# A change to a kernel

A Trainium2 kernel in raw Bass. Each change is traced through the code before it is run; then its result is given, and at the end why.

## The inputs

From the reference program:

~~~python
D_MODEL = 1024
BATCH = 1
SEQ = 256
DEPTH = 2
HEAD_DIM = 64
GRID_W = 64
Q_BLOCK = 128
EPS = 1e-6
NEG_BIG = -1e30
F_MIN = 1e-6
A_HEADS = 6
A_KV_HEADS = 2
ROPE_THETA = 10000.0
B_HEADS = 4
B_KEY_DIM = 64
B_CHUNK = 64
C_HEADS = 6
C_KV_HEADS = 2
C_BRANCHES = ((128, 1), (512, 4), (2048, 16))
D_FF = 2816
CONV_W = 3
A_W = A_HEADS * HEAD_DIM
B_W = B_HEADS * HEAD_DIM
B_K = B_HEADS * B_KEY_DIM
C_W = C_HEADS * HEAD_DIM
MIX_W = A_W + B_W + C_W
SPLITS = (A_W, A_KV_HEADS * HEAD_DIM, A_KV_HEADS * HEAD_DIM,
          B_K, B_K, B_K, B_W, B_W,
          C_W, C_KV_HEADS * HEAD_DIM, C_KV_HEADS * HEAD_DIM)
IN_W = sum(SPLITS)
CONV_CH = 512
CONV_K = 3
FOX_HEADS = 8
FOX_WIDTH = FOX_HEADS * HEAD_DIM
EVEN_IN = 3 * CONV_CH + 3 * FOX_WIDTH + FOX_HEADS
NSA_GROUPS = 4
NSA_HPG = 4
NSA_HEADS = NSA_GROUPS * NSA_HPG
NSA_WIDTH = NSA_HEADS * HEAD_DIM
NSA_KV = NSA_GROUPS * HEAD_DIM
CMP_LEN = 32
CMP_STRIDE = 16
SLC_LEN = 64
SLC_TOPN = 16
WINDOW = 512
SLC_QCHUNK = 16
def setup_inputs(seed=0):
    out = dict(first_inputs(seed))
    for name, value in second_inputs(seed + 1).items():
        if name != "x":
            out[name + "_2"] = value
    return out
def setup_inputs(seed=0):
    import zlib
    import numpy as np
    out = dict(_drawn_inputs(seed))
    spreads = {}
    factors = {'norm_g': 4.089,
     'a_q_norm': 8.0,
     'a_k_norm': 8.0,
     'b_out_norm': 8.0,
     'c_q_norm': 8.0,
     'c_k_norm': 8.0,
     'conv_b': 5.767,
     'ada_b_2': 5.015,
     'norm_g_2': 2.739,
     'even_q_g_2': 56.248,
     'even_k_g_2': 56.525,
     'odd_b_gate_2': 64.0,
     'odd_q_g_2': 47.817,
     'odd_k_g_2': 43.206,
     'odd_cmp_pos_2': 50.295,
     'rel_table_2': 26.28,
     'even_b_f_2': 30.912,
     'odd_cmp_w1_2': 3.312,
     'odd_cmp_w2_2': 2.738,
     'peer_w_q_2': 3.102,
     'peer_keys_2': 3.149,
     'peer_u_2': 3.807,
     'peer_v_2': 3.122}
    for name, (base, spread) in spreads.items():
        noise = np.random.default_rng([zlib.crc32(name.encode()), seed]).standard_normal(out[name].shape)
        drawn = base * np.exp(spread * noise) if base else spread * noise
        out[name] = jnp.asarray(drawn.astype(out[name].dtype))
    for name, factor in factors.items():
        out[name] = (out[name] * factor).astype(out[name].dtype)
    return out
~~~

## The kernel

This version passes the check below. Parts that the changes do not touch are left out, as marked.

~~~python
import math
from contextlib import ExitStack
import numpy as np
import concourse.bass as bass
from concourse import mybir
F32 = mybir.dt.float32
BF16 = mybir.dt.bfloat16
U32 = mybir.dt.uint32
ALU = mybir.AluOpType
ACT = mybir.ActivationFunctionType
AX = mybir.AxisListType
P = 128
# ... lines 13 to 15 left out
DC = D // P
TT = T // P
DEPTH = 2
# ... lines 19 to 21 left out
FF = 2816
FC = FF // P
# ... lines 24 to 26 left out
RING = 8
# ... lines 28 to 33 left out
U_IN, U_OUT, U_UP, U_DOWN = 22, DC, 2 * FC, FC
U_LAYER = U_IN + U_OUT + U_UP + U_DOWN
U_FOX = 25 + DC
# ... lines 37 to 39 left out
B_PEER = (B_FOX + U_FOX + U_PQ, B_FOX + U_FOX + U_PQ + 2 * NK + U_NSA + U_PQ)
# ... lines 41 to 43 left out
NG = NK // RING
# ... lines 45 to 47 left out
NS = sum(n for _, n in SETS)
ND = T - NS
SET_ROWS = [PH * TOPK * n // P for _, n in SETS]
NR = sum(SET_ROWS)
# ... lines 52 to 54 left out
def columns():
    at, n = {}, 0
    for l in range(DEPTH):
        for name, k in (("ng1", DC), ("ng2", DC), ("cw0", 2 * FC), ("cw1", 2 * FC), ("cw2", 2 * FC), ("cb", 2 * FC),
# ... lines 59 to 67 left out
        at[name] = n
# ... lines 69 to 144 left out
def lay_out(x):
# ... lines 146 to 193 left out
    for l in range(DEPTH):
# ... lines 195 to 202 left out
        assert len(tiles) == U_IN
# ... lines 204 to 209 left out
        for i in range(FC):
            for s in (i, FC + i):
                units.append(tile_unit(wu[:, s * P:(s + 1) * P]))
        blocks = g["w_down"][l].reshape(FC, P, DC, P).transpose(2, 0, 1, 3).reshape(FC, 8, P, P)
        units += list(blocks.transpose(0, 2, 1, 3).reshape(FC, P, UNIT))
# ... lines 215 to 260 left out
def build(nc, io, out):
    ctx = ExitStack()
    with ctx:
# ... lines 264 to 269 left out
        ring = sb("ring", [P, RING, DC, P])
# ... lines 271 to 288 left out
        def place(*shape):
# ... lines 290 to 292 left out
            assert top[0] <= 128 * T, top[0]
# ... lines 294 to 323 left out
        assert top[0] <= after_levels
# ... lines 325 to 340 left out
        zT = place(FC, T)
# ... lines 342 to 347 left out
        assert len(ada_first) == 16
# ... lines 349 to 376 left out
        assert top[0] <= common
        acts = arena[:, 0:NK * ND].rearrange("p (j t) -> p j t", t=ND)
        acts_g = arena[:, 0:NK * ND].rearrange("p (g k t) -> p g k t", k=RING, t=ND)
# ... lines 380 to 399 left out
        assert top[0] <= NK * ND
# ... lines 401 to 428 left out
        NATT = 12
# ... lines 430 to 436 left out
        for l in range(DEPTH):
# ... lines 438 to 451 left out
            plan(("up", l), FC)
# ... lines 453 to 458 left out
        plan(("attF",), 8)
        plan(("foxout",), 3)
        plan_halves(5)
        for k in range(4):
            plan(("pq", 0), 1, k)
            if k:
                plan(("ps", 0), 1, k - 1)
        plan(("ps", 0), 5, 3)
        plan(("norm", 6), 1)
        beside = {3: [("kc", 1, 0), ("vc", 2, 0)], 4: [("statK", 1, 0)], 6: [("statN", 4, 0)], 8: [("statN", 2, 4)],
                  10: [("cs", 2, 0)], 9: [("ct", 1, 0)]}
        for k in NSA_ORDER:
            plan(("cmp",) if k == "w1" else ("nin",), 2 if k == "w1" else 1, 0 if k == "w1" else k)
            for name, n, first in beside.get(k, ()):
                plan((name,), n, first)
        plan(("attN",), 16)
        plan(("nsaout",), 3)
        plan_halves(7)
        for k in range(4):
            plan(("pq", 1), 1, k)
            if k:
                plan(("ps", 1), 1, k - 1)
        plan(("ps", 1), 5, 3)
        bank_of = lambda *j: banks[job[j] % 4]
        filled = lambda *j: (sem(f"filled{job[j] % 4}"), job[j] // 4 + 1)
        freed = lambda *j: (sem(f"freed{job[j] % 4}"), job[j] // 4 + 1)
        class Unit:
            def __init__(self, q, kz, v, bias, out, gate=None, forget=None, pre=None, first=True, last=True):
                self.q, self.kz, self.v, self.bias, self.out = q, kz, v, bias, out
                self.gate, self.forget, self.pre, self.first, self.last = gate, forget, pre, first, last
        window = lambda t: slice(P - P * t, P - P * t + T)
        def units_of(l):
            us = []
            for q, kz, v, al, o in ((rawA, kzA, vA, None, 0), (rawC, kzC, vC, alibi, 5)):
                for p in range(3):
                    for t in range(TT):
                        b = None if al is None else al[:, p::3, window(t)]
                        us.append(Unit(q[:, p, t * P:(t + 1) * P], kz, v, b, mixT[:, o + p, t * P:(t + 1) * P]))
            return us
        def fox_units():
            return [Unit(rawF[:, c, t * P:(t + 1) * P], kzF[:, c], vF[:, c],
                         causal[:, P - P * t:2 * P].unsqueeze(1).broadcast_to([P, 2, P * (t + 1)]),
                         mixT[:, 4 + c, t * P:(t + 1) * P], forget=(2 * c, 2 * c + 1))
                    for c in range(4) for t in range(TT)]
        def nsa_units():
            us = []
            for c in range(8):
                g2, j = c // 4, c % 4
                for t in range(TT):
                    for br in range(2):
                        at = (8 * g2 + j) * 3 + 1 + br
                        us.append(Unit(rawQ[:, c, t * P:(t + 1) * P], kzN[:, br, g2], vN[:, br, g2],
                                       bias[:, 2 * c:2 * c + 2, :] if t else bias[:, 2 * c:2 * c + 2, P:T],
                                       mixT[:, c, t * P:(t + 1) * P], gate=gates[:, t, at:at + 13:12],
                                       pre=(Vc[:, g2, j], pcT[:, t, g2]) if br == 0 else None,
                                       first=br == 0, last=br == 1))
            return us
        keys_of = lambda un: un.bias.shape[-1] if un.bias is not None else T
        A0, F0, N0 = 0, DEPTH * NATT, DEPTH * NATT + 8
        N_ATT = N0 + 32
        all_units = [un for l in range(DEPTH) for un in units_of(l)] + fox_units() + nsa_units()
        biased = [un.bias is not None for un in all_units]
        def scores_read(u):
# ... lines 522 to 531 stand in the diff
        HALVED = (1, 2, 3, 4, 5, 7)
        half_of = lambda t: slice(t * P, (t + 1) * P)
        PACED = EARLY_DOTS + 2 * GATES * 23 // 32 + 3
        dots_at = lambda step: EARLY_DOTS + step * 23 // 32
        row_set = lambda k: 0 if k < SET_ROWS[0] else 1
        ex = ctx.enter_context(nc.Block())
        def counter(eng, chain):
            n = {}
            def seq(ins, signal=chain, value=None):
                if value is None:
                    n[signal] = n.get(signal, 0) + 1
                    ins.then_inc(sem(signal), 1)
                    eng.wait_ge(sem(signal), n[signal])
                else:
                    ins.then_inc(signal, 1)
                    eng.wait_ge(signal, value)
            return seq
        @ex.sync
        def _(sp):
            sp.dma_start(crow[:, 0], io["c_rows"][:, 0]).then_inc(sem("c_in"), 16)
            sp.dma_start(params[:, :], io["params"]).then_inc(sem("params_in"), 16)
            ada_n = [0]
            def load_ada(k):
                for _ in range(min(k, EARLY - ada_n[0])):
                    n = ada_n[0]
                    if n >= 16 + ADA_RING:
                        sp.wait_ge(sem("ada_used"), n - ADA_RING + 1)
                    elif n >= 16:
                        sp.wait_ge(sem("ada_used"), 16)
                    arrived = sem(f"ada_first{n // 2}") if n < 16 else sem(f"ada_in{n % ADA_RING}")
                    sp.dma_start(ada_slot(n), io["ada"][n // ADA, n % ADA]).then_inc(arrived, 16)
                    ada_n[0] += 1
            def load_unit(src, u):
                if u >= RING:
                    sp.wait_ge(sem("units_used"), u - RING + 1)
                sp.dma_start(ring[:, u % RING].rearrange("p c n -> p (c n)"), src)\
                    .then_inc(sem(f"unit_in{u % RING}"), 16)
            load_ada(4)
            sp.dma_start(xT[:, :, :], io["xT_in"]).then_inc(sem("x_in"), 16)
            sp.dma_start(consts[:, 0:FIRST], io["consts"][:, 0:FIRST]).then_inc(sem("ones_in"), 16)
            load_ada(12)
            for l in range(DEPTH):
                turns = iter(ADA_TURNS[l][1:])
                for k in range(U_LAYER):
                    load_unit(io["stream_first"][l * U_LAYER + k], l * U_LAYER + k)
                    if l == 0 and k == 1:
                        sp.dma_start(consts[:, FIRST:N_CONST], io["consts"][:, FIRST:]).then_inc(sem("consts_in"), 16)
                    if l == 0 and k == RING - 1:
                        sp.dma_start(mixc, io["mixer_consts"]).then_inc(sem("mixc_in"), 16)
                    if l == 0 and k == RING:
# ... lines 582 to 593 stand in the diff
            def load_experts(p):
                for side in range(2):
                    base = B_PEER[p] + side * NK
                    groups = io[("peer_u", "peer_v")[side]][p].rearrange("(g k) p n -> g k p n", k=RING)
                    with sp.Fori(0, NG) as g:
                        for k in range(RING):
                            sp.wait_ge(sem("units_used"), g * RING + (base + k - RING + 1))
                            sp.dma_start(ring[:, (base + k) % RING].rearrange("p (o c) n -> p o (c n)", o=1),
                                         groups[bass.ds(g, 1), k].rearrange("o p n -> p o n"))\
                                .then_inc(sem(f"unit_in{(base + k) % RING}"), 16)
            sp.dma_start(keysb[:, :], io["small"][:, 2 * P:4 * P]).then_inc(sem("keys_in"), 16)
# ... lines 605 to 611 stand in the diff
                load_unit(io["stream_nsa"][k], B_NSA + k)
                if k == 6:
                    sp.wait_ge(sem("sums_y"), 1)
                    sp.dma_start(bias.rearrange("p h k -> p (h k)"), io["rel"]).then_inc(sem("rel_in"), 16)
                    sp.dma_start(keysb[:, :], io["small"][:, 4 * P:6 * P]).then_inc(sem("keys_in"), 16)
            load_experts(1)
            for k in range(4):
                sp.wait_ge(sem("x_ready"), 4 * 7 + k + 1)
                sp.dma_start(out[:, 2 * k:2 * k + 2], xT[:, 2 * k:2 * k + 2]).then_inc(sem("out_written"), 16)
            sp.wait_ge(sem("out_written"), 4 * 16)
        @ex.tensor
        def _(pe):
            state = {"unit": -1, "pending": 0, "held": 0}
            def mm(o, lhsT, rhs, start=True, stop=True, signal=None, **kw):
                ins = nc.tensor.matmul(o, lhsT, rhs, start=start, stop=stop, **kw)
                if signal is not None:
                    ins.then_inc(signal, 1)
                elif state["pending"]:
                    ins.then_inc(sem("units_used"), 1)
                    state["pending"] -= 1
            def next_unit(hold=False):
                if hold:
                    state["held"] += 1
                elif state["unit"] >= 0:
                    state["pending"] += 1 + state["held"]
                    state["held"] = 0
                state["unit"] += 1
                u = state["unit"]
                pe.wait_ge(sem(f"unit_in{u % RING}"), 16 * (u // RING + 1))
                return ring[:, u % RING]
            def open_job(*j):
                if job[j] >= 4:
                    pe.wait_ge(freed(*j)[0], freed(*j)[1] - 1)
                return bank_of(*j)
            def norm_stat(o):
                b = open_job("norm", o, 0)
                for c in range(DC):
                    if c % 2 == 0:
                        pe.wait_ge(sem("sq_ready"), 4 * o + c // 2 + 1)
                    mm(b[:, 0:T], ones, sq[:, c], c == 0, c == DC - 1, filled("norm", o, 0)[0] if c == DC - 1 else None)
            def norm_part(o, t, chunks):
                b = open_job("norm", o, t) if 0 in chunks else bank_of("norm", o, t)
                for c in chunks:
                    if t == 0 and c == 6:
                        pe.wait_ge(sem("sq_half"), HALVED.index(o) + 1)
                    elif c % 2 == 0:
                        pe.wait_ge(sem("sq_ready"), 4 * o + c // 2 + 1)
                    mm(b[:, 0:P], ones, sq[:, c, half_of(t)], c == 0, c == DC - 1,
                       None if c < DC - 1 else filled("norm", o, t)[0])
            def last_tiles(o, src):
                w = [next_unit(), next_unit(hold=True)]
                for t in range(TT):
                    b = open_job("half", o, t)
                    for k in range(2):
                        for c in range(DC):
                            mm(b[:, k * P:(k + 1) * P], w[k][:, c], src[:, c, half_of(t)], c == 0, c == DC - 1,
                               filled("half", o, t)[0] if k and c == DC - 1 else None)
                        if t and not k:
                            norm_part(o, 0, (6, 7))
                    norm_part(o, t, range(6))
            def first_tiles(j, o):
# ... lines 673 to 723 left out
            def attention(name, us, u0, beside={}):
                n, jobs = len(us), 0
                for step in range(n + 4):
                    if step in beside:
                        beside[step]()
                    if step < n:
                        u, un = u0 + step, us[step]
                        nk = keys_of(un)
                        if u >= 2:
                            pe.wait_ge(*scores_read(u - 2))
                        for hh in range(2):
                            f = un.forget is not None
                            mm(S(u)[:, hh, 0:nk], un.q, un.kz[:, hh, 0:nk], stop=not f,
                               signal=sem("scores_filled") if hh and not f else None)
                            if f:
                                mm(S(u)[:, hh, 0:nk], sel8[:, un.forget[hh]], cum[:, 0:nk], start=False,
                                   signal=sem("scores_filled") if hh else None)
                    if 0 <= step - 3 < n:
                        u, un = u0 + step - 3, us[step - 3]
                        nc_ = keys_of(un) // P
                        pe.wait_ge(sem("probs_ready"), 2 * (u + 1))
                        if u >= 2:
                            pe.wait_ge(sem("pt_ready"), u - 1)
                        for hh in range(2):
                            for c in range(nc_):
                                ins = nc.tensor.transpose(PTb(u)[:, hh, c], pr[:, u % 4, hh, c * P:(c + 1) * P], ident)
                                if hh and c == nc_ - 1:
                                    ins.then_inc(sem("pt_filled"), 1)
                    if 0 <= step - 4 < n:
                        u, un = u0 + step - 4, us[step - 4]
                        nc_ = keys_of(un) // P
                        pe.wait_ge(sem("pt_ready"), u + 1)
                        if un.first:
                            j = (*name, jobs)
                            jobs += 1
                            ob = open_job(*j)
                        if un.pre is not None:
                            mm(ob[:, 0:P], un.pre[0], un.pre[1], True, False)
                        for hh in range(2):
                            for c in range(nc_):
                                end = hh and c == nc_ - 1
                                mm(ob[:, 0:P], un.v[:, c, hh], pt[:, u % 2, hh, c],
                                   un.first and un.pre is None and hh + c == 0, bool(end) and un.last,
                                   None if not end else filled(*j)[0] if un.last else sem("pv_mid"))
            pe.wait_ge(sem("ones_in"), 16)
            for l in range(DEPTH):
# ... lines 770 to 811 left out
                attention(("att", l), units_of(l), l * NATT,
# ... lines 813 to 822 left out
                for k in range(1, FC):
# ... lines 824 to 827 left out
                for k in range(3):
                    b = open_job("down", l, k)
                    for j in range(2):
                        for c in range(FC):
                            at = (2 * k + j) * FC + c
                            if at % 8 == 0:
                                w = next_unit()
                            if k == 0 and j == 0:
                                pe.wait_ge(sem("z_ready"), l * FC + c + 1)
                            mm(b[:, j * T:(j + 1) * T], w[:, at % 8], zT[:, c], c == 0, c == FC - 1,
                               filled("down", l, k)[0] if j and c == FC - 1 else None)
                o = 2 * l + 2
                halves = [open_job("half", o, t) for t in range(TT)]
                for c in range(FC):
                    at = 6 * FC + c
                    if at % 8 == 0:
                        w = next_unit()
                    for t in range(TT):
                        mm(halves[t][:, 0:P], w[:, at % 8], zT[:, c, half_of(t)], c == 0, c == FC - 1)
                blocks = []
                for t in range(TT):
                    for c in range(FC):
                        at = 7 * FC + c
# ... lines 851 to 854 left out
                        mm(halves[t][:, P:2 * P], blocks[c], zT[:, c, half_of(t)], c == 0, c == FC - 1,
                           filled("half", o, t)[0] if c == FC - 1 else None)
# ... lines 857 to 877 left out
            def experts(p):
# ... lines 879 to 894 left out
                gate_at = {k * RING // GPG: k for k in range(2 * GPG)}
                def inputs(g0, g1, gates, beside={}):
                    n = 2 if gates else 1
                    with pe.Fori(0, (g1 - g0) // n) as g:
                        for k in range(n * RING):
                            u = base + g0 * RING + k
# ... lines 901 to 904 left out
                            pe.wait_ge(sem(f"unit_in{u % RING}"), g * (16 * n) + 16 * (u // RING + 1))
                            if k % 2 == 0:
                                pe.wait_ge(sem("act_freed"), g * (4 * n) + ((p * NG + g0) * 4 + k // 2 + 1))
                            for c in range(DC):
                                ins = nc.tensor.matmul(banks[k // 2 % 4][:, (k % 2) * ND:(k % 2 + 1) * ND],
                                                       ring[:, u % RING, c], hT[:, c, NS:T], start=c == 0, stop=c == DC - 1)
# ... lines 911 to 945 left out
                def outputs(g0, g1, gates):
                    n = 2 if gates else 1
                    a = acts[:, g0 * RING:g1 * RING].rearrange("p (g k) t -> p g k t", k=n * RING)
                    with pe.Fori(0, (g1 - g0) // n) as g:
                        for k in range(n * RING):
                            u = base2 + g0 * RING + k
                            if gates and k in gate_at:
                                gates_of(1, g, gate_at[k])
                            pe.wait_ge(sem(f"unit_in{u % RING}"), g * (16 * n) + 16 * (u // RING + 1))
                            for c in range(DC):
                                ins = nc.tensor.matmul(lev[c // 4][:, (c % 4) * T + NS:(c % 4 + 1) * T], ring[:, u % RING, c],
# ... lines 957 to 963 left out
                def add_rows(i):
                    t0, n = SETS[i]
                    pe.wait_ge(sem("rows_used"), p * NR + sum(SET_ROWS[:i + 1]))
# ... lines 967 to 980 left out
            for k in FOX_ORDER[1:]:
# ... lines 982 to 985 left out
                elif k == 12:
# ... lines 987 to 997 left out
            attention(("attF",), fox_units(), F0)
            mixed = {4 + c: [freed("attF", 2 * c + t) for t in range(TT)] for c in range(4)}
            mixed[0] = [(sem("conv_out"), 1)]
            for k in range(3):
                b = open_job("foxout", k)
                tile_T(b, 0, mixT, None, before={} if k else mixed)
                tile_T(b, 1, mixT, filled("foxout", k)[0])
# ... lines 1005 to 1056 left out
            for k in NSA_ORDER:
# ... lines 1058 to 1064 left out
                elif k == 10:
# ... lines 1066 to 1071 left out
                elif k == 4:
                    stat_of_compressed()
                elif k == 6:
                    stats(0, 4, 1)
                elif k == 8:
                    stats(4, 6, 2)
                elif k == 10:
# ... lines 1079 to 1084 left out
            attention(("attN",), nsa_units(), N0)
# ... lines 1086 to 1094 left out
        def _(act):
# ... lines 1096 to 1163 left out
            def attention(name, us, u0, beside={}):
                n, jobs = len(us), 0
                ends = []
                mids = 0
                for un in us:
                    if un.last:
                        ends.append(filled(*name, jobs))
                        jobs += 1
                    else:
                        mids += 1
                        ends.append((sem("pv_mid"), mids))
                for step in range(n + 3):
                    if step in beside:
                        beside[step]()
                    if step < n:
                        u, nk = u0 + step, keys_of(us[step])
                        if not biased[u]:
                            wait(sem("max_ready"), u + 1 - sum(biased[:u]))
                        if u >= 4:
                            wait(sem("pt_filled"), u - 3)
                        for hh in range(2):
                            if biased[u]:
                                wait(sem("scores_read"), 2 * sum(biased[:u]) + hh + 1)
                                A(pr[:, u % 4, hh, 0:nk], sc[:, u % 2, hh, 0:nk], ACT.Exp, bias=nmax[:, u % 4, hh:hh + 1], scale=-1.0,
                                  accum_out=sums[:, u % 4, hh:hh + 1]).then_inc(sem("exp_ready"), 1)
                            else:
                                A(pr[:, u % 4, hh, 0:nk], S(u)[:, hh, 0:nk], ACT.Exp, bias=nmax[:, u % 4, hh:hh + 1],
                                  accum_out=sums[:, u % 4, hh:hh + 1]).then_inc(sem("exp_ready"), 1)
                    if 0 <= step - 3 < n:
                        u = u0 + step - 3
                        nc_ = keys_of(us[step - 3]) // P
                        wait(sem("pt_filled"), u + 1)
                        if step - 3 >= 2:
                            wait(*ends[step - 5])
                        A(pt[:, u % 2, :, 0:nc_], PTb(u)[:, :, 0:nc_], ACT.Copy).then_inc(sem("pt_ready"), 1)
# ... lines 1199 to 1284 left out
            for l in range(DEPTH):
# ... lines 1286 to 1296 left out
                for k in range(4, 11):
                    if k < 6:
                        drain(rawA[:, 2 * (k - 4):2 * (k - 4) + 2], "in", l, k)
                    elif k < 8:
                        drain(rawC[:, 2 * (k - 6):2 * (k - 6) + 2], "in", l, k)
                    elif k == 8:
# ... lines 1303 to 1310 left out
                    elif k == 9:
# ... lines 1312 to 1349 left out
                attention(("att", l), units_of(l), l * NATT, {4: outputs_B, NATT: prepare_B, NATT + 1: finish_B})
                A(gB, gB, ACT.Silu).then_inc(sem("gate_silu"), 1)
                norm(2 * l + 1)
                for k in range(FC):
                    wait(*filled("up", l, k))
                    g = l * FC + k
                    if g >= 4:
                        wait(sem("z_ready"), g - 3)
                    for hh in range(2):
                        n = hh * FC + k
# ... lines 1360 to 1367 left out
                gp = l * FC + FC - 1
                wait(*freed("up", l, FC - 1))
# ... lines 1370 to 1378 left out
            for k in FOX_ORDER:
# ... lines 1380 to 1384 left out
                elif k < 4:
                    A(prod[:, 2 * k - 4:2 * k - 2], pair(b), ACT.Copy).then_inc(freed("fin", k)[0], 1)
                elif 6 <= k < 10:
# ... lines 1388 to 1391 left out
                elif k == 12:
# ... lines 1393 to 1396 left out
                elif k >= 10:
# ... lines 1398 to 1405 left out
            attention(("attF",), fox_units(), F0)
# ... lines 1407 to 1414 left out
            for k in NSA_ORDER:
# ... lines 1416 to 1440 left out
                elif k < 6:
                    A(rawQ[:, 2 * k - 4:2 * k - 2], pair(b), ACT.Copy).then_inc(freed("nin", k)[0], 1)
                elif k < 8:
# ... lines 1444 to 1456 left out
                elif k == 4:
# ... lines 1458 to 1460 left out
                elif k == 5:
                    wait(*freed("nin", 5))
                    A(sq, rawQ, ACT.Square).then_inc(sem("sqN"), 1)
                elif k == 6:
# ... lines 1465 to 1468 left out
                elif k == 7:
                    wait(*freed("nin", 7))
                    A(sq[:, 0:4], rawK.rearrange("p a c t -> p (a c) t"), ACT.Square).then_inc(sem("sqN"), 1)
                elif k == 8:
# ... lines 1473 to 1479 left out
            attention(("attN",), nsa_units(), N0)
# ... lines 1481 to 1483 left out
        def _(pool):
            G = nc.gpsimd
            seq = counter(pool, "pool_chain")
            def attention(name, us, u0):
                for k in range(len(us)):
                    u = u0 + k
                    nk = keys_of(us[k])
                    pool.wait_ge(sem("rinv_ready"), u + 1)
                    for hh in range(2):
                        x = pr[:, u % 4, hh, 0:nk]
                        G.tensor_scalar(x, x, rinv[:, u % 4, hh:hh + 1], 1.0, ALU.mult, ALU.mult).then_inc(sem("probs_ready"), 1)
# ... lines 1495 to 1498 left out
            for l in range(DEPTH):
                attention(("att", l), units_of(l), l * NATT)
                for k in range(FC):
                    g = l * FC + k
                    pool.wait_ge(sem("a_silu"), g + 1)
                    G.tensor_tensor(zT[:, k], sa[:, g % 2], cv[:, g % 4, 1], ALU.mult).then_inc(sem("z_ready"), 1)
            attention(("attF",), fox_units(), F0)
# ... lines 1506 to 1518 left out
            attention(("attN",), nsa_units(), N0)
            fetch_rows(1)
        @ex.vector
        def _(dve):
# ... lines 1523 to 1527 left out
            def do_ada(k):
                for _ in range(min(k, EARLY - ada_n[0])):
                    n = ada_n[0]
                    if n < 16:
                        wait(sem(f"ada_first{n // 2}"), 32)
                    else:
                        wait(sem(f"ada_in{n % ADA_RING}"), 16 * ((n - 16) // ADA_RING + 1))
                    if n == DEPTH * ADA:
                        wait(sem("c_silu"), 2)
                    l, ch = n // ADA, n % ADA
                    seq(V.tensor_tensor_reduce(out=junk, in0=ada_slot(n), in1=crow[:, l // DEPTH], scale=1.0,
                                               scalar=0.0, op0=ALU.mult, op1=ALU.add,
                                               accum_out=mod[:, l, ch // DC, ch % DC:ch % DC + 1]), "ada_used")
                    ada_n[0] += 1
            def mods(l, a, b):
                m = mod[:, l, a:b]
                seq(V.tensor_tensor(m, m, col("bada", l, a * DC, (b - a) * DC).rearrange("p (a c) -> p a c", c=DC), ALU.add))
                for w in range(2):
                    if a <= 3 * w + 1 < b:
                        g = col(f"ng{w + 1}", l, 0, DC) if l < DEPTH else col("png", None, ((l - DEPTH) * 2 + w) * DC, DC)
                        seq(V.tensor_scalar(gscale[:, l, w], mod[:, l, 3 * w + 1], 1.0, None, ALU.add))
                        seq(V.tensor_tensor(gscale[:, l, w], gscale[:, l, w], g, ALU.mult))
# ... lines 1550 to 1559 left out
            def residual(o, name, l, which, beside=(0, 0, 0, 0), late=None):
                def add(b, k, of, w, signal):
                    for j in range(2):
                        c = 2 * k + j
                        V.scalar_tensor_tensor(out=xT[:, c, of], in0=b[:, j * w:(j + 1) * w],
                                               scalar=mod[:, l, which, c:c + 1], in1=xT[:, c, of],
                                               op0=ALU.mult, op1=ALU.add).then_inc(signal[0] if j else sem("x_half"), 1)
                    wait(*signal)
                def add_half(t):
                    wait(*filled("half", o, t))
                    add(bank_of("half", o, t), 3, half_of(t), P, freed("half", o, t))
                def scale(t, c, signal):
                    V.scalar_tensor_tensor(out=hT[:, c, half_of(t)], in0=xT[:, c, half_of(t)],
                                           scalar=gscale[:, o // 2, o % 2, c:c + 1], in1=rstd[:, half_of(t)],
                                           op0=ALU.mult, op1=ALU.mult).then_inc(sem(signal), 1)
                for k in range(3):
                    do_ada(beside[k])
                    wait(*filled(*name, k))
                    add(bank_of(*name, k), k, slice(0, T), T, freed(*name, k))
                    dve.sem_inc(sem("x_ready"), 1)
                do_ada(beside[3])
                if late:
                    late()
                add_half(0)
                wait(*freed("norm", o, 0))
                seq(V.reciprocal(rstd[:, half_of(0)], std[:, half_of(0)]))
                for c in range(DC):
                    scale(0, c, "half_scaled")
                    if c == 1:
                        add_half(1)
                        dve.sem_inc(sem("x_ready"), 1)
                wait(*freed("norm", o, 1))
                seq(V.reciprocal(rstd[:, half_of(1)], std[:, half_of(1)]))
                for c in range(DC):
                    scale(1, c, "h_scaled")
            def attention(name, us, u0, projections=None, beside={}):
                n, jobs = len(us), 0
                projections = projections or [0] * n
                for step in range(n + 5):
                    if step in beside:
                        beside[step]()
                    if step < n:
                        u = u0 + step
                        b, nk = us[step].bias, keys_of(us[step])
                        do_ada(projections[step])
                        wait(sem("scores_filled"), u + 1)
                        if u >= 2:
                            wait(sem("exp_ready"), 2 * (u - 1))
                        if b is None:
                            seq(V.tensor_reduce(nmax[:, u % 4], S(u)[:, :, 0:nk], AX.X, ALU.max, negate=True), "max_ready")
                        else:
                            for hh in range(2):
                                seq(V.tensor_tensor_reduce(out=sc[:, u % 2, hh, 0:nk], in0=S(u)[:, hh, 0:nk], in1=b[:, hh], scale=-1.0,
                                                           scalar=3e38, op0=ALU.add, op1=ALU.min,
                                                           accum_out=nmax[:, u % 4, hh:hh + 1]), "scores_read")
                    if 0 <= step - 1 < n:
                        u = u0 + step - 1
                        wait(sem("exp_ready"), 2 * (u + 1))
                        if u >= 4:
                            wait(sem("probs_ready"), 2 * (u - 3))
                        gate = us[step - 1].gate
                        if gate is None:
                            seq(V.reciprocal(rinv[:, u % 4], sums[:, u % 4]), "rinv_ready")
                        else:
                            seq(V.reciprocal(rinv[:, u % 4], sums[:, u % 4]))
                            seq(V.tensor_tensor(rinv[:, u % 4], rinv[:, u % 4], gate, ALU.mult), "rinv_ready")
                    if 0 <= step - 5 < n and us[step - 5].last:
                        j = (*name, jobs)
                        jobs += 1
                        wait(*filled(*j))
                        seq(V.tensor_copy(us[step - 5].out, bank_of(*j)[:, 0:P]), *freed(*j))
# ... lines 1631 to 1646 left out
            do_ada(14)
            invert_std(0)
            do_ada(2)
            mods(0, 0, 2)
            for l in range(DEPTH):
# ... lines 1652 to 1708 left out
                for step in range(NLEV + 2):
# ... lines 1710 to 1715 left out
                    if step == 1:
                        do_ada(ADA_LEVELS[l])
# ... lines 1718 to 1744 left out
                attention(("att", l), units_of(l), l * NATT, ADA_UNITS[l],
                          {0: lambda: roots_C(3), 1: lambda: roots_C(0), 2: lambda: roots_C(1), 3: lambda: roots_C(2), 4: norm_C, NATT + 2: lambda: roots_B(0), NATT + 3: lambda: roots_B(1)})
                norm_B()
                if l == 0:
                    mods(0, 2, 3)
                residual(2 * l + 1, ("out", l), l, 2, ADA_OUT[l], None if l else lambda: mods(0, 3, 5))
                for k in range(FC):
                    g = l * FC + k
                    wait(sem("conv_mid"), 2 * (g + 1))
                    b = bank_of("up", l, k)
                    for hh in range(2):
                        n = hh * FC + k
# ... lines 1757 to 1766 left out
                    do_ada(ADA_TURNS[l][1 + k])
                if l == 0:
                    mods(0, 5, 6)
                residual(2 * l + 2, ("down", l), l, 5, ADA_TURNS[l][1 + FC:], lambda: mods(l + 1, 0, 6))
# ... lines 1771 to 1890 left out
                        add()
                seq(V.memset(ysum[0], 0.0))
                choose(p, 0, 0, lambda: None)
                choose(p, 0, 1, lambda: expert_rows(p, 0))
                choose(p, 1, 0, lambda: expert_rows(p, 1), row)
                choose(p, 1, 1, lambda: None, row)
                seq(V.memset(ysum[1], 0.0))
                while done[0] < EARLY_DOTS:
                    row()
                wait(sem("chosen_T"), (p + 1) * TT)
                wait(*tokens_in(p, 1))
                seq(V.tensor_copy(part_b, chT[:, 2]))
                seq(V.tensor_copy(chT[:, 4], part_b))
                seq(V.tensor_tensor(chT[:, 3], chT[:, 2], chT[:, 4], ALU.subtract))
                seq(V.tensor_copy(chT[:, 2], part_b))
                seq(V.tensor_copy(part_b, chT[:, 3]))
                seq(V.tensor_copy(chT[:, 4], part_b))
                seq(V.tensor_tensor(chT[:, 3], chT[:, 3], chT[:, 4], ALU.subtract))
                if p == 0:
                    dve.sem_inc(sem("gates_used"), 2)
                def columns_of(step):
                    n = 2 * p * GATES + step
                    half, q = step // GATES, step % GATES
                    if n >= 2:
                        wait(sem("gates_filled"), n - 1)
                    for t in range(4):
                        at = 4 * q + t
                        ins = V.scalar_tensor_tensor(
                            out=hot_c[:, q % 2, t], in0=iota[:, half * HALF:(half + 1) * HALF].unsqueeze(1).broadcast_to([P, PARTS, HALF]),
                            scalar=chT[:, 1, at:at + 1], in1=chT[:, 2:5, at:at + 1].broadcast_to([P, PARTS, HALF]),
                            op0=ALU.is_equal, op1=ALU.mult)
                    ins.then_inc(sem("hot_cols"), 1)
                def weigh(step):
                    n = 2 * p * GATES + step
                    half, q = step // GATES, step % GATES
                    dst = acts[:, half * HALF:(half + 1) * HALF, 4 * q:4 * q + 4]
                    wait(sem("gates_filled"), n + 1)
                    V.tensor_tensor(dst, gate_banks[half][q % 2].rearrange("p (t x) -> p x t", t=4)[:, 0:HALF], dst, ALU.mult)\
                        .then_inc(sem("gates_used"), 1)
                columns_of(0)
                for step in range(2 * GATES):
                    if step % GATES == 0:
                        wait(sem("act_freed"), 4 + p * 4 * NG + (step // GATES + 1) * 2 * NG)
                    if step + 1 < 2 * GATES:
                        columns_of(step + 1)
                    weigh(step)
                    while done[0] < dots_at(step + 1):
                        row()
                while done[0] < NR:
                    row()
                while done[1] < NR:
                    add()
                wait(sem("sums_y"), p + 1)
                for c in range(DC):
                    V.scalar_tensor_tensor(out=xT[:, c], in0=lev[c // 4][:, (c % 4) * T:(c % 4 + 1) * T],
                                           scalar=mod[:, 2 + p, 5, c:c + 1], in1=xT[:, c], op0=ALU.mult, op1=ALU.add)\
                        .then_inc(sem("x_ready" if c % 2 else "x_half"), 1)
                dve.wait_ge(sem("x_ready"), 4 * (6 + 2 * p))
            seq(V.memset(fzero, 0.0))
            seq(V.memset(cum, 0.0))
            seq(V.memset(zero[:, :], 0.0))
            for i, (t0, n) in enumerate(SETS):
# ... lines 1953 to 1960 stand in the diff
            R8 = slice(0, 8)
            seq(V.tensor_scalar(cum[R8], bank_of("fin", 12)[R8, 0:T], col("bf")[R8], None, ALU.add), *freed("fin", 12))
            seq(V.scalar_tensor_tensor(out=lsig, in0=cum, scalar=-1.0, in1=cum, op0=ALU.mult, op1=ALU.max), "f_abs")
            wait(sem("f_e"), 1)
            seq(V.tensor_scalar(lsig, lsig, 1.0, None, ALU.add), "f_e1")
            wait(sem("f_ln"), 1)
            seq(V.tensor_scalar(cum[R8], cum[R8], 0.0, None, ALU.min))
            seq(V.tensor_tensor(lsig[R8], cum[R8], lsig[R8], ALU.subtract))
            seq(V.tensor_tensor_scan(cum[R8], lsig[R8], fzero[R8], 0.0, ALU.add, ALU.add))
            wait(*freed("statF", 3))
            seq(V.reciprocal(rsF, rsF))
            seq(V.scalar_tensor_tensor(out=rawF[:, 0:4], in0=rawF[:, 0:4], scalar=col("fq"), in1=rsF[:, 0:4], op0=ALU.mult, op1=ALU.mult))
            seq(k_norms(kzF, rawF[:, 4:8], rsF[:, 4:8], col("fk_lo"), col("fk_hi")), "qkF")
            for i in range(2):
                wait(*freed("fin", 2 + i))
                wait(*filled("fin", 4 + i))
                x = prod[:, 2 * i:2 * i + 2]
                seq(V.tensor_tensor(x, x, pair(bank_of("fin", 4 + i)), ALU.mult), *freed("fin", 4 + i))
            fcw = lambda j, c: col("fcw", None, 4 * j + c)
            for c in range(4):
                x, y = prod[:, c], cmid[:, c]
                seq(V.tensor_scalar(y, x, fcw(2, c), None, ALU.mult))
                seq(V.scalar_tensor_tensor(out=y[:, 1:T], in0=x[:, 0:T - 1], scalar=fcw(1, c), in1=y[:, 1:T], op0=ALU.mult, op1=ALU.add))
                seq(V.scalar_tensor_tensor(out=y[:, 2:T], in0=x[:, 0:T - 2], scalar=fcw(0, c), in1=y[:, 2:T], op0=ALU.mult, op1=ALU.add))
            wait(*freed("fin", 1))
# ... lines 1986 to 1993 stand in the diff
            seq(V.memset(cbias, NEG))
            seq(V.memset(pcs, 0.0))
            seq(V.memset(hidrep, 0.0), "nsa_zero")
            norm(6)
            for kv in range(2):
                seq(V.tensor_copy(kvc[:, kv, 2, :, 0:CMP_LEN // CMP_STRIDE],
                                  col("pos", None, kv * CMP_LEN, CMP_LEN).rearrange("p (n s) -> p s n", s=CMP_STRIDE)))
            dve.sem_inc(sem("pos_ready"), 1)
            for c in range(2):
                wait(*freed("vc", c))
                for i in range(8):
                    hh = i % 2
                    seq(V.tensor_scalar(Vc[:, c, i // 2, hh * HD:(hh + 1) * HD], vrep[:, c, hh * HD:(hh + 1) * HD],
                                        const("vmask")[:, i:i + 1], None, ALU.mult))
            dve.sem_inc(sem("Vc_ready"), 1)
            wait(*freed("statK", 0))
            seq(V.reciprocal(kcrs, kcrs))
            for hh, g in enumerate(("nkc_lo", "nkc_hi")):
                seq(V.scalar_tensor_tensor(out=kzc[:, hh], in0=kcn, scalar=col(g), in1=kcrs, op0=ALU.mult, op1=ALU.mult))
            dve.sem_inc(sem("kzc_ready"), 1)
            wait(*freed("statN", 3))
            seq(V.reciprocal(rsQ, rsQ))
            seq(V.scalar_tensor_tensor(out=rawQ, in0=rawQ, scalar=col("nq"), in1=rsQ, op0=ALU.mult, op1=ALU.mult), "q_ready")
            wait(*freed("statN", 5))
            seq(V.reciprocal(rsQ[:, 0:4], rsQ[:, 0:4]))
            seq(k_norms(kzN[:, 0], rawK[:, 0], rsQ[:, 0:2], col("nks_lo"), col("nks_hi")))
            seq(k_norms(kzN[:, 1], rawK[:, 1], rsQ[:, 2:4], col("nkw_lo"), col("nkw_hi")), "kN_ready")
            wait(*filled("nin", 10))
            for t in range(TT):
                seq(V.tensor_tensor(gates[:, t], bank_of("nin", 10)[:, t * P:t * P + 48], col("bgate", None, 0, 48), ALU.add),
                    *(freed("nin", 10) if t else ()))
            seq(V.tensor_scalar(gates, gates, -80.0, -1.0, ALU.max, ALU.mult), "g_pre")
            wait(sem("g_exp"), 1)
            seq(V.tensor_scalar(gates, gates, 1.0, None, ALU.add))
            seq(V.reciprocal(gates, gates))
            wait(sem("cbias_ready"), TT)
            pc = lambda t: pcs[:, t, :, 0:N_CMP]
            hb = lambda a, t: a[:, t].unsqueeze(2).broadcast_to([P, NSA_H, N_CMP])
            for t in range(TT):
                wait(*filled("cs", t))
                sco = bank_of("cs", t)[:, 0:T].rearrange("p (h n) -> p h n", h=NSA_H)[:, :, 0:N_CMP]
                seq(V.scalar_tensor_tensor(out=pc(t), in0=sco, scalar=1.0, in1=cbias[:, t, :, 0:N_CMP],
                                           op0=ALU.mult, op1=ALU.add), *freed("cs", t))
                seq(V.tensor_reduce(cmx[:, t], pc(t), AX.X, ALU.max))
                seq(V.tensor_tensor(pc(t), pc(t), hb(cmx, t), ALU.subtract), "cs_diff")
            for t in range(TT):
                wait(sem("cs_exp"), t + 1)
                seq(V.tensor_reduce(csm[:, t], pc(t), AX.X, ALU.add))
                seq(V.reciprocal(csm[:, t], csm[:, t]))
                gt = gates[:, t].rearrange("p (g h j b) -> p g j h b", g=2, h=2, b=3)[:, :, :, :, 0]
                s4 = csm[:, t].rearrange("p (g j h) -> p g j h", g=2, h=2)
                seq(V.tensor_tensor(s4, s4, gt, ALU.mult))
                seq(V.tensor_tensor(pc(t), pc(t), hb(csm, t), ALU.mult))
                seq(V.tensor_tensor(pc(t), pc(t), cmask[:, t].unsqueeze(1).broadcast_to([P, NSA_H, N_CMP]), ALU.mult), "pcs_ready")
            wait(*freed("nin", 9))
            dve.sem_inc(sem("vN_ready"), 1)
            wait(sem("rel_in"), 16)
            attention(("attN",), nsa_units(), N0)
            residual(7, ("nsaout",), 3, 2)
            experts(1)
INPUTS = ("xT_in", "params", "consts", "mixer_consts", "rel", "c_rows", "ada", "small",
# ... lines 2055 to 2065 left out
~~~

## The check

Each version is built for the chip and then run in the instruction-level simulator with its race detector on. The run must end, and the outputs must be finite and agree with the reference within bounds. A version can fail by a data race, a semaphore race, a deadlock, NaN or inf, wrong values, a read of memory that it has not written, or a refusal by the build. The simulator fills memory that was never written with NaN and refuses most reads of bytes that still belong to an earlier tile.

## Change 1, to the kernel above

~~~diff
--- before.py
+++ after.py
@@ -522,10 +522,10 @@
             if biased[u]:
                 return sem("scores_read"), 2 * sum(biased[:u + 1])
             return sem("exp_ready"), 2 * (u + 1)
-        ADA_TURNS = [[24] + [2] * FC + [8, 8, 8, 0], [0] + [2] * FC + [8, 8, 8, 0]]
+        ADA_TURNS = [[24] + [2] * FC + [8, 8, 8, 0], [0] + [2] * 16 + [3] * 6 + [6, 6, 6, 0]]
         ADA_LEVELS, ADA_UNITS, ADA_OUT = [4, 0], [[0] * 6 + [1] * 6, [0] * NATT], [(5, 5, 4, 0), (0, 0, 0, 0)]
         EARLY = 2 * DEPTH * ADA
-        ADA_FOX = EARLY - 16 - sum(map(sum, ADA_TURNS))
+        assert EARLY - 16 - sum(map(sum, ADA_TURNS)) == 16
         FIRST = CONST["ones"][1]
         EARLY_DOTS = 16
         LAG = 2
@@ -582,12 +582,12 @@
                         sp.dma_start(crow[:, 1], io["c_rows"][:, 1]).then_inc(sem("c2_in"), 16)
                     if k == RING + 2:
                         load_ada(ADA_LEVELS[l])
-                    if k == U_IN + 5:
-                        load_ada(ADA_TURNS[l][0] - ADA_LEVELS[l])
+                    if l == 0 and k in (U_IN + 5, U_IN + 7):
+                        load_ada(14 if k == U_IN + 5 else ADA_TURNS[0][0] - ADA_LEVELS[0] - 14)
                     at = k - (U_IN + U_OUT)
                     if at >= 6 and at % 2 == 0 and at < U_UP + 6:
                         load_ada(next(turns))
-                    elif at >= U_UP + 10 and (at - U_UP) % 5 == 1:
+                    elif at - U_UP in (8, 13, 18):
                         load_ada(next(turns))
                 for n in turns:
                     load_ada(n)
@@ -605,7 +605,7 @@
             sp.dma_start(w2bd[:, :, :].rearrange("p a m -> p (a m)"), io["small"][:, 0:2 * P]).then_inc(sem("w2_in"), 16)
             for k in range(U_FOX + U_PQ):
                 load_unit(io["stream_fox"][k], B_FOX + k)
-                if k >= RING - 1:
+                if k >= U_FOX - DC:
                     load_ada(2)
             load_experts(0)
             for k in range(U_NSA + U_PQ):
@@ -1953,8 +1953,6 @@
                 seq(V.tensor_reduce(folds[:, t0:t0 + n], ident.rearrange("p (s n) -> p n s", n=n), AX.X, ALU.add))
             for i, at in enumerate((const("first"), iota[:, 0:TOPK])):
                 seq(V.tensor_copy(steps[:, i], at.unsqueeze(2).broadcast_to([P, TOPK, HB])))
-            do_ada(ADA_FOX)
-            mods(3, 0, 6)
             seq(V.memset(vF, 0.0), "vF_zero")
             pair = lambda b: b[:, :].rearrange("p (a t) -> p a t", a=2)
             wait(*filled("fin", 12))
@@ -1986,8 +1984,9 @@
             seq(V.tensor_tensor(mixT[:, 0:4], cmid, cbT, ALU.mult), "conv_out")
             wait(*freed("fin", 11))
             dve.sem_inc(sem("vF_ready"), 1)
-            attention(("attF",), fox_units(), F0)
-            residual(5, ("foxout",), 2, 2)
+            attention(("attF",), fox_units(), F0, [2] * 8)
+            do_ada(EARLY)
+            residual(5, ("foxout",), 2, 2, late=lambda: mods(3, 0, 6))
             experts(0)
             seq(V.memset(vN, 0.0))
             seq(V.memset(kvc[:, :, 2], 0.0))
~~~

### Trace

**Step 1. The hunks.**
- Hunk 1: `ADA_TURNS[1]` becomes `[0] + [2]*16 + [3]*6 + [6,6,6,0]`. `ADA_FOX` is gone and an assert replaces it.
- Hunk 2 (SP): the 20 ada loads at `k == U_IN + 5` become 14 there and the rest at `U_IN + 7`. The down-phase loads move to `at - U_UP in (8, 13, 18)`. Touches the ada slots, `ada_in*`, `ada_used`.
- Hunk 3 (SP): in the fox stream, `load_ada(2)` starts at `k >= U_FOX - DC` instead of `RING - 1`.
- Hunk 4 (DVE): `do_ada(ADA_FOX)` and `mods(3, 0, 6)` leave the start of fox.
- Hunk 5 (DVE): attF gets projections `[2] * 8`, then `do_ada(EARLY)`, and `mods(3, 0, 6)` runs as `late` of residual 5.

**Step 2. Sums.** `EARLY - 16` uses ADA, whose line is left out. `mod[:, l, ch // DC, ...]` with six rows of DC = 8 gives 48, so EARLY = 192. Layer 0 turns: 24 + 44 + 24 = 92. Layer 1: 0 + 32 + 18 + 18 = 68. 192 - 16 - 160 = 16, so the assert holds, and `ADA_FOX` has no other printed use.

**Step 3. SP loads against turns, layer 0.** After the first 16, `k == 10` loads 4, k = 27 loads 14, and k = 29 loads 24 - 4 - 14 = 6, giving 40. The iterator holds 26 entries: at = 6, 8, ..., 48 takes 22, at = 52, 57, 62 (k = 82, 87, 92, all below 96) takes three, and the tail loop takes the final 0. Total 108. Layer 1 adds 50 + 18, total 176. Every entry is taken once.

**Step 4. Can the split at `U_IN + 7` starve layer 0's attention?** `load_unit` for k = 29 waits `units_used >= 29 - 8 + 1 = 22`. PE adds a unit's mark only at the following `next_unit`: `state["pending"] += 1 + state["held"]`. With 22 input units opened, at most 21 marks exist before the out projection opens its first unit, so this load and the six adas behind it stall until attention ends. DVE needs 16 + 4 + 6 = 26 adas through attention, and 34 stand ahead of this load on SP. The 14 of `ADA_OUT` come in `residual`, once PE has moved on to the out projection. This split is sound.

**Step 5. Down-phase loads.** The first group sits behind unit at = 52, which waits until unit 44's mark, made when unit 45 opens inside down job 0. That job needs no ada of this group. The group at 57 needs unit 50 open (down job 1), and the one at 62 needs unit 55 open (down job 2, weights 88 to 131, where 88 // 8 = 11). Those jobs wait for banks freed by up jobs, which precede `residual`. An ada load also waits `ada_used >= n - ADA_RING + 1`; the new counts follow the DVE's own order. In layer 1, entries 16 to 21 are 3 on both sides. No cycle appears.

**Step 6. Who reads mod[3] and gscale[3] before the moved `mods`?** Layer 2 mods need 144 chunks and 176 are done by the end of layer 1. Residual 5 reads `mod[:, 2, 2]` and `gscale[:, 2, 1]`; `experts(0)` reads `mod[:, 2, 5]`. The first printed user of row 3 is `norm(6)`, after residual 5 on the same DVE queue, with `seq` waiting on each write. All 192 chunks are needed by `late`, and `do_ada(EARLY)` is clamped by `min(k, EARLY - ada_n[0])`. This move closes. Each added reduction goes through `seq(..., "ada_used")`, so `junk` is not overwritten while in flight. The placement of `junk` and of the ada slots is left out, so whether they share bytes with fox tensors cannot be decided here.

**Step 7. Does the fox stream deliver 16 adas in time for attF?** The loop runs k = 0 to 32 for fox. U_FOX = 25 + 8 = 33, so loads begin at k = 25, starting from n = 176:
- k = 25: unit 25, then adas 176, 177.
- k = 28: unit 28, then adas 182, 183.
- k = 31: unit 31, then adas 188, 189.
- k = 32: unit 32, then adas 190, 191.

The queue executes `load_unit` first, and its `sp.wait_ge(sem("units_used"), u - RING + 1)` stands in front of the ada DMAs. For unit 32 the value is B_FOX + 25. For unit 31 it is B_FOX + 24.

**Step 8. How far can `units_used` climb before attF finishes?** EVEN_IN is 1536 + 1536 + 8 = 3080 columns, so 24 full tiles and one partial: the 25 units before the DC output units. PE uses them in the `fin` jobs, in the order of `FOX_ORDER`, before attF. When fox unit 24 (the 25th) opens, accumulated marks total B_FOX + 24, from the accounting in step 4; `hold` can only postpone marks. The mark for unit 24 needs the `next_unit` of unit 25, which belongs to `foxout`, after `attention(("attF",), fox_units(), F0)` in PE's program. PE attention calls no `next_unit` and has no `beside` there. Its plain matmuls can flush pending marks but create none. Lines 987 to 997 are left out, and a manual mark there cannot be seen; the printed mechanism has none.

So unit 31 can load and unit 32 cannot until attF has ended on PE. Only 14 fox adas, 176 to 189, are issued by then.

**Step 9. DVE through attF.** `fox_units()` has 4 * 2 = 8 units. In each step `do_ada(projections[step])` stands before `wait(sem("scores_filled"), u + 1)`.
- Step 0 consumes 176, 177.
- Step 3 consumes 182, 183.
- Step 6 consumes 188, 189.
- Step 7 asks for 190 and waits on `ada_in{190 % ADA_RING}` for a count that only its DMA gives.

That DMA stands behind unit 32 on SP. DVE therefore never writes the `scores_read` result of unit 7. ACT does not get unit 7's maximum, GpSimd never raises `probs_ready` to `2 * (u + 1)`, and PE stays in attF at its transposes of unit 7. Unit 25 is never opened. The cycle is SP on PE, PE on DVE (through GpSimd and ACT), DVE on SP.

**Step 10. Did the earlier version avoid this?** There `load_ada(2)` began at k = 7 and all 16 were queued by k = 14, whose unit needs only seven fox units used. DVE waited for them before fin 12, with plenty of marks to come. The shift to k = 25 removed that margin, and the last pair falls behind the one unit that attF blocks. ADA_RING does not help: it can only add waits. Nor does DMA timing, since the DMA is never issued; the Trainium skill's DMA page says semaphore waits happen on the issuing sequencer before dispatch, so a blocked SP holds everything behind it.

**Step 11. Weighing.** The turns, the down-phase loads and the moved `mods` hold up. A sharing of bytes by the ada slots is only possible and rests on unseen lines. The cycle at attF step 7 holds on every schedule the printed lines allow. The forecast is a hang, with the reservation that an unseen PE line might mark unit 24 early.

Verdict before the run: it deadlocks (chance of passing: 10 in 100).

### Result

The version deadlocked.

~~~text
DeadlockException: Deadlock detected!
simulate(): machine quiescent with 15 timeline(s) still parked — deadlock:
  Core 0: ACT waits for DVE, DVE waits for SP, SP waits for PE, PE waits for ACT.
  The program has branches, so an instruction said to be still to come may never run.
  Core 0: ACT is stuck at I-9873 (Activation, kernel.py:1187): scores_read (Sem160) is 38 and must be >= 39. DVE I-20395 (ISA, kernel.py:1612) would add 1, but comes 7 instructions after I-15675, where DVE is stuck; 65 more instructions would add to it.
  Cor
~~~

## Trying a fix

Steps 7 to 9 found this. `scores_read` at 38 is 24 from the layers plus 14 from seven fox units; ACT's 39 is the eighth's, and DVE waits for SP's ada 190. The last pair must stand before unit 32's load, so the pairs start one unit earlier.

~~~diff
--- before.py
+++ after.py
@@ -606,5 +606,5 @@
             for k in range(U_FOX + U_PQ):
                 load_unit(io["stream_fox"][k], B_FOX + k)
-                if k >= U_FOX - DC:
+                if k >= U_FOX - DC - 1:
                     load_ada(2)
             load_experts(0)
~~~

Pairs now go out at k = 24 to 31. Unit 31 needs B_FOX + 24 marks, which the failed run evidently supplied, and units up to 24, all that PE needs before attF, load before any fox ada. A stall on `ada_used` then ends by DVE's own use in attF. The risk is that the unseen placement of the ada slots or `junk` shares bytes with tensors of attF, a race the deadlock could have hidden. Chance of passing: 77 in 100.

The patched version passed the check.

The patched version's pass bears out the count; it was not run on a chip. The patch cures the fault: all sixteen fox adas now stand ahead of unit 32. It gives up one unit of the later start, so a pair precedes unit 25. The code shows another place, which was not run: `[2] * 8` could end in 0, as `do_ada(EARLY)` after attF takes the rest. The other hunks were not tested alone.

## Why change 1 failed

The deciding rule is in the code: program order on one queue behind a semaphore wait. `load_unit` waits before the ada DMAs that follow it, and the printed `next_unit` marks a unit only when the next one opens, which for fox unit 24 is in foxout, after attF. Before the change the last pair followed unit 14, whose wait the fox projections alone could meet. The Trainium skill's DMA page puts such waits on the issuing sequencer, so a chip would hang too (not run).

The trace in hindsight. The forecast was right, and by the true cause; steps 7 and 8 decided it with the count B_FOX + 25 against B_FOX + 24. Step 9 is false in "PE stays in attF at its transposes of unit 7": ACT's stop at unit 7's exp withholds the copy of unit 4, so PE stops at step 8 on `pe.wait_ge(sem("pt_ready"), u + 1)`, before the transposes of unit 6. The cycle closes there through ACT, without GpSimd, as the message has it. Step 8's doubt about left-out lines 987 to 997 is settled: no early mark broke the cycle. Step 6's doubt about shared ada bytes is settled for the simulator by the pass of the patched version, which keeps the moved loads.

To carry over. When prefetches are moved later on a queue that also loads ring slots, compute for each prefetch the release count that the loads ahead of it wait for, and check that the work which must run before that release is given does not itself wait, directly or through other engines, for the prefetched data.
